# Layer-norm gain and bias divided between GpSimd and Vector by token half, with the final output-projection and FFN slabs and the first FFN weight split rescheduled around it

A Trainium2 kernel in raw Bass, reviewed for correctness before it was run.

## The reference

~~~python
import math
import jax, jax.numpy as jnp
from jax import lax
import numpy as np
D_MODEL = 2048
BATCH = 1
SEQ = 256
DEPTH = 1
MIX_WIDTH = D_MODEL
RWKV_WIDTH = MIX_WIDTH // 2
RWKV_HEAD_DIM = 64
RWKV_HEADS = RWKV_WIDTH // RWKV_HEAD_DIM
DECAY_LORA = max(32, int(round(1.8 * RWKV_WIDTH ** 0.5 / 32)) * 32)
AAA_LORA = max(32, int(round(1.8 * RWKV_WIDTH ** 0.5 / 32)) * 32)
GATE_LORA = max(32, int(round(0.6 * RWKV_WIDTH ** 0.8 / 32)) * 32)
RWKV_COLS = 3 * RWKV_WIDTH + DECAY_LORA + AAA_LORA + GATE_LORA
DIFF_WIDTH = MIX_WIDTH - RWKV_WIDTH
DIFF_HEAD_DIM = 64
DIFF_V_DIM = 2 * DIFF_HEAD_DIM
DIFF_HEADS = DIFF_WIDTH // DIFF_V_DIM
DIFF_COLS = 3 * DIFF_WIDTH
IN_COLS = RWKV_COLS + DIFF_COLS
D_FF = 4 * D_MODEL
ROPE_THETA = 10000.0
Q_BLOCK = 128
LN_EPS = 1e-5
RWKV_GN_EPS = 64e-5
SUBLN_EPS = 1e-5
DEEPNORM_ALPHA = (2 * DEPTH) ** 0.25
DEEPNORM_BETA = (8 * DEPTH) ** -0.25
kernel_name = "hymba_rwkv7_diffattn_deepnorm"
def _layer_norm(x, gain, bias):
    xf = x.astype(jnp.float32)
    mean = xf.mean(-1, keepdims=True)
    var = jnp.square(xf - mean).mean(-1, keepdims=True)
    return ((xf - mean) * lax.rsqrt(var + LN_EPS) * gain + bias).astype(x.dtype)
def _token_shift(p):
    return jnp.pad(p, ((0, 0), (1, 0), (0, 0)))[:, :-1]
def _rwkv7_mixer(proj, mu, w0, w_up, a0, a_up, g_up, k_k, k_a, r_k, gn_gain, gn_bias):
    B, S, _ = proj.shape
    H, N = RWKV_HEADS, RWKV_HEAD_DIM
    p = proj.astype(jnp.float32)
    mixed = p + (_token_shift(p) - p) * mu
    splits = [RWKV_WIDTH, 2 * RWKV_WIDTH, 3 * RWKV_WIDTH,
              3 * RWKV_WIDTH + DECAY_LORA, 3 * RWKV_WIDTH + DECAY_LORA + AAA_LORA]
    r, k, v, w_d, a_d, g_d = jnp.split(mixed, splits, axis=-1)
    w = -jax.nn.softplus(-(w0 + jnp.tanh(w_d) @ w_up)) - 0.5
    decay = jnp.exp(-jnp.exp(w))
    a = jax.nn.sigmoid(a0 + a_d @ a_up)
    g = jax.nn.sigmoid(g_d) @ g_up
    heads = lambda t: t.reshape(B, S, H, N)
    kk = heads(k * k_k)
    kk = kk / jnp.maximum(jnp.sqrt(jnp.sum(jnp.square(kk), -1, keepdims=True)), 1e-12)
    k = k * (1.0 + (a - 1.0) * k_a)
    r_h, k_h, v_h, w_h, a_h = heads(r), heads(k), heads(v), heads(decay), heads(a)
    def step(state, inp):
        r_t, w_t, k_t, v_t, kk_t, a_t = inp
        sa = jnp.einsum('bhij,bhj->bhi', state, -kk_t)
        state = (state * w_t[..., None, :]
                 + sa[..., :, None] * (kk_t * a_t)[..., None, :]
                 + v_t[..., :, None] * k_t[..., None, :])
        return state, jnp.einsum('bhij,bhj->bhi', state, r_t)
    xs = tuple(jnp.moveaxis(t, 1, 0) for t in (r_h, w_h, k_h, v_h, kk, a_h))
    _, y = lax.scan(step, jnp.zeros((B, H, N, N), jnp.float32), xs)
    y = jnp.moveaxis(y, 0, 1)
    mean = y.mean(-1, keepdims=True)
    var = jnp.square(y - mean).mean(-1, keepdims=True)
    y = ((y - mean) * lax.rsqrt(var + RWKV_GN_EPS)).reshape(B, S, RWKV_WIDTH) * gn_gain + gn_bias
    bonus = (jnp.sum(r_h * k_h * r_k, -1, keepdims=True) * v_h).reshape(B, S, RWKV_WIDTH)
    return ((y + bonus) * g).astype(proj.dtype)
def _rotary_tables(positions):
    inv_freq = ROPE_THETA ** (-jnp.arange(0, DIFF_HEAD_DIM, 2, dtype=jnp.float32) / DIFF_HEAD_DIM)
    ang = positions.astype(jnp.float32)[..., None] * inv_freq
    return jnp.cos(ang)[:, :, None, None, :], jnp.sin(ang)[:, :, None, None, :]
def _apply_rotary(t, cos, sin):
    t1, t2 = jnp.split(t.astype(jnp.float32), 2, axis=-1)
    return jnp.concatenate([t1 * cos - t2 * sin, t2 * cos + t1 * sin], -1)
def _diff_attention(proj, cos, sin, lq1, lk1, lq2, lk2, subln_gain, lambda_init):
    B, S, _ = proj.shape
    H, d = DIFF_HEADS, DIFF_HEAD_DIM
    q, k, v = jnp.split(proj, [DIFF_WIDTH, 2 * DIFF_WIDTH], axis=-1)
    q = _apply_rotary(q.reshape(B, S, H, 2, d), cos, sin).transpose(0, 2, 3, 1, 4)
    k = _apply_rotary(k.reshape(B, S, H, 2, d), cos, sin).transpose(0, 2, 3, 1, 4)
    v = v.reshape(B, S, H, DIFF_V_DIM).transpose(0, 2, 1, 3).astype(jnp.float32)
    lam = (jnp.exp(jnp.sum(lq1.astype(jnp.float32) * lk1))
           - jnp.exp(jnp.sum(lq2.astype(jnp.float32) * lk2)) + lambda_init)
    scale = d ** -0.5
    key_pos = jnp.arange(S)
    def query_block(i):
        start = i * Q_BLOCK
        qb = lax.dynamic_slice_in_dim(q, start, Q_BLOCK, axis=3)
        s = jnp.einsum('bhcqd,bhckd->bhcqk', qb, k) * scale
        q_pos = start + jnp.arange(Q_BLOCK)
        s = jnp.where(key_pos[None, :] <= q_pos[:, None], s, -1e30)
        p = jax.nn.softmax(s, axis=-1)
        attn = p[:, :, 0] - lam * p[:, :, 1]
        return jnp.einsum('bhqk,bhkd->bhqd', attn, v)
    out = lax.map(query_block, jnp.arange(S // Q_BLOCK))
    out = out.transpose(1, 0, 3, 2, 4).reshape(B, S, H, DIFF_V_DIM)
    out = out * lax.rsqrt(jnp.square(out).mean(-1, keepdims=True) + SUBLN_EPS) * subln_gain
    out = out * (1.0 - lambda_init)
    return out.reshape(B, S, DIFF_WIDTH).astype(proj.dtype)
def setup_inputs(seed: int = 0) -> dict:
    key = jax.random.key(seed)
    ks = jax.random.split(key, 26)
    L = DEPTH
    def nrm(k, shape, scale):
        return jax.random.normal(k, shape, jnp.float32) * scale
    col_scale = np.ones((IN_COLS,), np.float32)
    col_scale[2 * RWKV_WIDTH:3 * RWKV_WIDTH] = DEEPNORM_BETA
    col_scale[RWKV_COLS + 2 * DIFF_WIDTH:] = DEEPNORM_BETA
    x = nrm(ks[0], (BATCH, SEQ, D_MODEL), 1.0)
    positions = jnp.tile(jnp.arange(SEQ, dtype=jnp.int32)[None, :], (BATCH, 1))
    w_in = nrm(ks[1], (L, D_MODEL, IN_COLS), D_MODEL ** -0.5) * jnp.asarray(col_scale)
    mu_shift = jax.random.uniform(ks[2], (L, RWKV_COLS), jnp.float32)
    rwkv_w0 = jax.random.uniform(ks[3], (L, RWKV_WIDTH), jnp.float32, -6.5, -1.5)
    rwkv_w_up = nrm(ks[4], (L, DECAY_LORA, RWKV_WIDTH), 0.5 * DECAY_LORA ** -0.5)
    rwkv_a0 = nrm(ks[5], (L, RWKV_WIDTH), 0.5)
    rwkv_a_up = nrm(ks[6], (L, AAA_LORA, RWKV_WIDTH), AAA_LORA ** -0.5)
    rwkv_g_up = nrm(ks[7], (L, GATE_LORA, RWKV_WIDTH), GATE_LORA ** -0.5)
    rwkv_k_k = 0.85 + nrm(ks[8], (L, RWKV_WIDTH), 0.05)
    rwkv_k_a = 1.0 + nrm(ks[9], (L, RWKV_WIDTH), 0.05)
    rwkv_r_k = nrm(ks[10], (L, RWKV_HEADS, RWKV_HEAD_DIM), 0.1)
    rwkv_gn_gain = 1.0 + nrm(ks[11], (L, RWKV_WIDTH), 0.05)
    rwkv_gn_bias = nrm(ks[12], (L, RWKV_WIDTH), 0.02)
    diff_lambda_q1 = nrm(ks[13], (L, DIFF_HEAD_DIM), 0.1)
    diff_lambda_k1 = nrm(ks[14], (L, DIFF_HEAD_DIM), 0.1)
    diff_lambda_q2 = nrm(ks[15], (L, DIFF_HEAD_DIM), 0.1)
    diff_lambda_k2 = nrm(ks[16], (L, DIFF_HEAD_DIM), 0.1)
    diff_subln_gain = 1.0 + nrm(ks[17], (L, DIFF_V_DIM), 0.05)
    w_out = nrm(ks[18], (L, MIX_WIDTH, D_MODEL), MIX_WIDTH ** -0.5 * DEEPNORM_BETA)
    ln1_gain = 1.0 + nrm(ks[19], (L, D_MODEL), 0.05)
    ln1_bias = nrm(ks[20], (L, D_MODEL), 0.02)
    w_ff1 = nrm(ks[21], (L, D_MODEL, D_FF), D_MODEL ** -0.5 * DEEPNORM_BETA)
    w_ff2 = nrm(ks[22], (L, D_FF, D_MODEL), D_FF ** -0.5 * DEEPNORM_BETA)
    ln2_gain = 1.0 + nrm(ks[23], (L, D_MODEL), 0.05)
    ln2_bias = nrm(ks[24], (L, D_MODEL), 0.02)
    return {
        'x': x, 'positions': positions, 'w_in': w_in, 'mu_shift': mu_shift,
        'rwkv_w0': rwkv_w0, 'rwkv_w_up': rwkv_w_up, 'rwkv_a0': rwkv_a0, 'rwkv_a_up': rwkv_a_up,
        'rwkv_g_up': rwkv_g_up, 'rwkv_k_k': rwkv_k_k, 'rwkv_k_a': rwkv_k_a, 'rwkv_r_k': rwkv_r_k,
        'rwkv_gn_gain': rwkv_gn_gain, 'rwkv_gn_bias': rwkv_gn_bias,
        'diff_lambda_q1': diff_lambda_q1, 'diff_lambda_k1': diff_lambda_k1,
        'diff_lambda_q2': diff_lambda_q2, 'diff_lambda_k2': diff_lambda_k2,
        'diff_subln_gain': diff_subln_gain, 'w_out': w_out,
        'ln1_gain': ln1_gain, 'ln1_bias': ln1_bias, 'w_ff1': w_ff1, 'w_ff2': w_ff2,
        'ln2_gain': ln2_gain, 'ln2_bias': ln2_bias,
    }
def reference(x, positions, w_in, mu_shift, rwkv_w0, rwkv_w_up, rwkv_a0, rwkv_a_up,
              rwkv_g_up, rwkv_k_k, rwkv_k_a, rwkv_r_k, rwkv_gn_gain, rwkv_gn_bias,
              diff_lambda_q1, diff_lambda_k1, diff_lambda_q2, diff_lambda_k2,
              diff_subln_gain, w_out, ln1_gain, ln1_bias, w_ff1, w_ff2, ln2_gain, ln2_bias):
    cos, sin = _rotary_tables(positions)
    for l in range(DEPTH):
        lambda_init = 0.8 - 0.6 * math.exp(-0.3 * l)
        proj = x @ w_in[l]
        y_rwkv = _rwkv7_mixer(proj[..., :RWKV_COLS], mu_shift[l], rwkv_w0[l], rwkv_w_up[l],
                              rwkv_a0[l], rwkv_a_up[l], rwkv_g_up[l], rwkv_k_k[l], rwkv_k_a[l],
                              rwkv_r_k[l], rwkv_gn_gain[l], rwkv_gn_bias[l])
        y_diff = _diff_attention(proj[..., RWKV_COLS:], cos, sin, diff_lambda_q1[l],
                                 diff_lambda_k1[l], diff_lambda_q2[l], diff_lambda_k2[l],
                                 diff_subln_gain[l], lambda_init)
        mix = jnp.concatenate([y_rwkv, y_diff], axis=-1) @ w_out[l]
        x = _layer_norm(DEEPNORM_ALPHA * x + mix, ln1_gain[l], ln1_bias[l])
        h = jnp.square(jax.nn.relu(x @ w_ff1[l])) @ w_ff2[l]
        x = _layer_norm(DEEPNORM_ALPHA * x + h, ln2_gain[l], ln2_bias[l])
    return x
_drawn_inputs = setup_inputs
def setup_inputs(seed=0):
    import zlib
    import numpy as np
    out = dict(_drawn_inputs(seed))
    spreads = {}
    factors = {'rwkv_w_up': 8.0,
     'rwkv_k_k': 29.387,
     'rwkv_k_a': 5.435,
     'rwkv_gn_gain': 6.133,
     'rwkv_gn_bias': 28.647,
     'diff_lambda_q1': 3.738,
     'diff_lambda_k1': 5.661,
     'diff_lambda_q2': 3.682,
     'diff_lambda_k2': 5.097,
     'diff_subln_gain': 4.336,
     'ln1_bias': 2.854,
     'ln2_bias': 2.838}
    for name, (base, spread) in spreads.items():
        noise = np.random.default_rng([zlib.crc32(name.encode()), seed]).standard_normal(out[name].shape)
        drawn = base * np.exp(spread * noise) if base else spread * noise
        out[name] = __import__('jax').numpy.asarray(drawn.astype(out[name].dtype))
    for name, factor in factors.items():
        out[name] = (out[name] * factor).astype(out[name].dtype)
    return out
~~~

## The kernel before

This version passed the check below.

Parts that the change does not touch are left out, as marked.

~~~python
import math
from contextlib import ExitStack
import numpy as np
import concourse.bass as bass
from concourse import mybir
ALU = mybir.AluOpType
ACT = mybir.ActivationFunctionType
F32 = mybir.dt.float32
F32R = mybir.dt.float32r
I32 = mybir.dt.int32
AX_X = mybir.AxisListType.X
P = 128
D = 2048
S = 256
TT_ = S // P
DFF = 4 * D
RW = D // 2
HD = 64
NB = RW // P
DH = 8
KT = D // P
C = 64
NC = S // C
LORA_W, LORA_A, LORA_G = 64, 64, 160
RCOLS = 3 * RW + LORA_W + LORA_A + LORA_G
ALPHA = 2.0 ** 0.25
LAMBDA_INIT = 0.8 - 0.6 * math.exp(-0.3 * 0)
LN_EPS, GN_EPS, SUB_EPS = 1e-5, 64e-5, 1e-5
DECAY = math.exp(-0.5)
NEG = -1e30
UNITS = 32
SLAB = 2048
G_LORA, N_LORA = 0, 3
G_MIX = G_LORA + N_LORA
N_QK = 8
N_MIX = 3 * RW // 256 + N_QK
PER = 5
G_VD = G_MIX + 2 * N_MIX
G_OUT = G_VD + 8
# ... lines 40 to 42 left out
G_END = G_FF2 + DFF // P
NST, NHL = 4, 2
V_MU, V_KK, V_KA, V_RK, V_A0, V_GG, V_GB, V_SG, V_INVF, V_SIGN, V_GNEPS, V_SUBEPS, V_LNEPS = (
    0, 27, 35, 43, 51, 59, 67, 75, 76, 77, 78, 79, 80)
V_IN = 81
V_OMMU, V_OMKA, V_G08 = 81, 108, 116
V_ALL = 120
C_SU, C_IU, C_SL, C_ID, C_BD, C_ONE = 0, 128, 256, 384, 512, 640
C_SMALL = 768
C_LEV, C_M1T = 768, 768 + 6 * 128
C_ATT = C_M1T + 128
C_ALL = C_ATT + 384
# ... lines 55 to 74 left out
def build(nc, t):
    ctx = ExitStack()
    with ctx:
        BASE, SL_BYTES = 16512, 8192
        SMALL = BASE + 25 * SL_BYTES
# ... lines 80 to 83 left out
        def sem(name):
            return ctx.enter_context(nc.semaphore(name))
# ... lines 86 to 120 left out
        AT = at("AT", 8, [P, 16, P])
        TM = at("TM", 9, [P, 16, P])
        XM = at("XM", 10, [P, 16, P])
# ... lines 124 to 158 left out
        ps = ctx.enter_context(nc.psum_tensor("ps", [P, 8, 512], F32))
# ... lines 160 to 190 left out
            sem("level_done"))
        s_tr, s_trc = sem("transposed"), sem("transposed_copied")
        s_kb, s_kbm, s_z1p, s_z1 = sem("kb_products"), sem("kb_masked"), sem("z1_products"), sem("z1_ready")
        s_gm = sem("state_decay_masks")
        s_ks, s_zc, s_u, s_uc, s_sp, s_stm, s_st = (
            sem("state_term"), sem("z_ready"), sem("u_products"), sem("u_ready"), sem("state_products"),
            sem("state_sum"), sem("state_ready"))
        s_rb, s_rbm, s_y, s_yc = sem("read_products"), sem("read_masked"), sem("y_products"), sem("y_copied")
        s_mean, s_cen, s_gsq, s_var, s_sd, s_gn, s_gate, s_yg = (
            sem("gn_means"), sem("gn_centred"), sem("gn_squares"), sem("gn_vars"), sem("gn_roots"),
            sem("gn_step"), sem("gate_ready"), sem("rwkv_out_ready"))
        s_ahi, s_alo = sem("moving_hi_ready"), sem("moving_lo_ready")
        s_row, s_ln, s_std, s_rs, s_nrmq, s_gq, s_lnd, s_lnp, s_lnk = (
            sem("row_sums_ready"), sem("ln_moments"), sem("ln_roots"), sem("ln_scales"), sem("ln_normalised"),
            sem("ln_gained"), sem("ln_done_vector"), sem("ln_done_pool"), sem("ln_chain"))
        s_xt, s_x1h, s_x1l = sem("x1_transposed"), sem("x1_hi"), sem("x1_lo")
        s_relu, s_ff = sem("relu_ready"), sem("hidden_ready")
        block = ctx.enter_context(nc.Block())
        def col(v, n=0):
            return vec[:, v + n:v + n + 1]
        def vcol(v, blk):
            return vec[:, bass.ds(blk + v, 1)]
        def over(ap, n):
            return ap.unsqueeze(1).broadcast_to([ap.shape[0], n, ap.shape[1]])
        def f(ap):
            return ap.bitcast(F32)
        SU, IU, ID = cst[:, C_SU:C_SU + P], cst[:, C_IU:C_IU + P], cst[:, C_ID:C_ID + P]
        BD, ONE = cst[:, C_BD:C_BD + P], cst[:, C_ONE:C_ONE + P]
        M1, M1T = levc[:, 0, :], levc[:, 6, :]
        def banks(a, n=2, lo=0, hi=512):
            return ps[:, a:a + n, lo:hi]
        def units(g):
            return [(hp * 4 + b2 * 2 + a, hp, 2 * g + b2, a) for hp in range(2) for b2 in range(2) for a in range(TT_)]
        def quad(s):
            return [(4 * s + j, P * j, s % 2, 2 * (s // 2) + j // 2, j % 2) for j in range(4)]
        def TTm(u):
            return TTh[u // 16][:, u % 16, :]
        def unit(b, hp, a):
            return (b // 2) * 8 + hp * 4 + (b % 2) * 2 + a
        STEPS = [(half, lev, s) for half in range(2) for lev in range(6) for s in range(4)]
        PER_HEAD = len(STEPS) // DH
        def setups(n):
            return sum(lev == 0 for _, lev, _ in STEPS[:n + 1])
        def updates(n):
            return n + 1 - setups(n)
        def by_pool(n, a, q):
            return q % 2 == 0 and (n, a) != (0, 1)
        def ln_done(eng, n, a, q):
            before = [by_pool(*m) for m in np.ndindex(2, TT_, 4) if m <= (n, a, q)]
            if before[-1]:
                eng.wait_ge(s_lnp, sum(before))
            else:
                eng.wait_ge(s_lnd, len(before) - sum(before))
        def hr(hp):
            return slice(HD * hp, HD * hp + HD)
        def tok(a):
            return slice(P * a, P * a + P)
        @block.sync
        def _(sp):
            def slab(n, k, src):
                if not (isinstance(n, int) and n < NST):
                    sp.wait_ge(s_lo, n - (NST - 1))
                sp.dma_start(stage[k % NST][:, :], src).then_inc(s_stage[k % NST], 16)
            def slabs(base, first, last, src):
                with sp.Fori(first, last) as i:
                    for k in range(4):
                        slab(i * 4 + (base + k), base + k, src[bass.ds(i * 4 + k, 1), :, :])
            def x_piece(j):
# ... lines 259 to 272 left out
            for g in range(G_OUT // 4 * 4, G_OUT):
                slab(g, g, t["w_in"][g])
            sp.wait_ge(s_lo, G_OUT)
            sp.dma_start(amask[:, :], t["consts"][:, C_ATT:C_ATT + 3 * P]).then_inc(s_attc, 16)
            for j in range(4):
# ... lines 278 to 283 left out
            for g in range(G_OUT, G_OUT + 4):
                slab(g, g, t["w_out"][g - G_OUT])
            sp.dma_start(xres[:, :, :], t["x"].rearrange("(a p) d -> p a d", p=P)).then_inc(s_xres, 16)
            sp.dma_start(gain1[:, :], t["ln1_gain"].partition_broadcast(P)).then_inc(s_ln1c, 16)
            sp.dma_start(bias1[:, :], t["ln1_bias"].partition_broadcast(P)).then_inc(s_ln1c, 16)
            slabs(G_OUT + 4, 0, KT // 4 - 1, t["w_out"][4:, :, :])
            slabs(G_FF1, 0, N_FF1 // 2, t["w_ff1"])
            sp.dma_start(gain2[:, :], t["ln2_gain"].partition_broadcast(P)).then_inc(s_ln2c, 16)
            sp.dma_start(bias2[:, :], t["ln2_bias"].partition_broadcast(P)).then_inc(s_ln2c, 16)
            slabs(G_FF2, 0, DFF // P // 4, t["w_ff2"])
            for a in range(TT_):
                for q in range(4):
                    ln_done(sp, 1, a, q)
                    cols = slice(512 * q, 512 * q + 512)
                    sp.dma_start(t["out"][tok(a), cols], xres[:, a, cols]).then_inc(s_out, 16)
            sp.wait_ge(s_out, 16 * 4 * TT_)
        @block.tensor
        def _(pe):
            def mm(out, lhsT, rhs, start=True, stop=True):
                return pe.matmul(out, lhsT, rhs, start=start, stop=stop, skip_group_check=True)
            def halves_ready(g):
                pe.wait_ge(s_hi, g + 1)
                pe.wait_ge(s_lo, g + 1)
            def chunk(b0, g, k0, width=256, slabs=2, ready=None):
                kts = SLAB // width
                for s in range(slabs):
                    w = (k0 + s) % NHL
                    halves_ready(g + s)
                    for j in range(kts):
                        k = s * kts + j
                        if ready and k % 4 == 0:
                            pe.wait_ge(ready[0], ready[1] + k // 4)
                        for fb in range(width // P):
                            acc = ps[:, b0 + fb, 0:S]
                            cols = slice(j * width + fb * P, j * width + fb * P + P)
                            mm(acc, whi[w][:, cols], acthi[:, k, :], start=(k == 0), stop=False)
                            mm(acc, whi[w][:, cols], actlo[:, k, :], start=False, stop=False)
                            last = mm(acc, wlo[w][:, cols], acthi[:, k, :], start=False, stop=(k == KT - 1))
                    last.then_inc(s_used, 1)
            def rows(g, k0, n, first, last_):
                w, h = k0 % NHL, n % 2
                halves_ready(g)
                for a in range(TT_):
                    for q in range(4):
                        acc = ps[:, 4 * a + q, :]
                        cols = slice(512 * q, 512 * q + 512)
                        mm(acc, shi[h][:, tok(a)], whi[w][:, cols], start=first, stop=False)
                        mm(acc, slo[h][:, tok(a)], whi[w][:, cols], start=False, stop=False)
                        last = mm(acc, shi[h][:, tok(a)], wlo[w][:, cols], start=False, stop=last_)
                last.then_inc(s_used, 1)
            def last_rows(g, n):
                for m in range(2):
                    halves_ready(g + m)
                    pe.wait_ge(s_ahi, n + m + 1)
                    pe.wait_ge(s_alo, n + m + 1)
                for a in range(TT_):
                    for q in range(4):
                        acc = ps[:, 4 * a + q, :]
                        cols = slice(512 * q, 512 * q + 512)
                        for m in range(2):
                            w, h = (g + m) % NHL, (n + m) % 2
                            mm(acc, shi[h][:, tok(a)], whi[w][:, cols], start=False, stop=False)
                            mm(acc, slo[h][:, tok(a)], whi[w][:, cols], start=False, stop=False)
                            last = mm(acc, shi[h][:, tok(a)], wlo[w][:, cols], start=False, stop=(m == 1))
                        if (a, q) != (TT_ - 1, 3):
                            last.then_inc(s_row, 1)
                last.then_inc(s_used, 2)
            chunk(0, 0, 0, ready=(s_xlo, 1))
            chunk(2, 2, 2, width=128, slabs=1)
            pe.wait_ge(s_cst, 16)
            pe.wait_ge(s_lup, 32)
            pe.wait_ge(s_lora, 1)
            pe.wait_ge(s_vec, 1)
            for a in range(TT_):
                for q in range(2):
                    mm(ps[:, 4 + 2 * a + q, :], wt[:, tok(a)], wup[:, 512 * q:512 * q + 512]).then_inc(s_z, 1)
            for n in range(2 * NB):
                b, bk = n % NB, 4 + n % 4
                if n < 4:
                    pe.wait_ge(s_sig, n + 1)
                else:
                    pe.wait_ge(s_itemd, n - 3)
                if n < NB:
                    mm(ps[:, bk, 0:S], aup[64:128, P * b:P * b + P], wa[64:128, :]).then_inc(s_item, 1)
                else:
                    for a in range(TT_):
                        last = mm(ps[:, bk, 256 * a:256 * a + 256], sig[:, a, P * b:P * b + P],
# ... lines 371 to 384 left out
            for m in range(2):
                pe.wait_ge(s_free, 2 + N_MIX - 1 + m)
                for s in range(4):
# ... lines 388 to 390 left out
                    for j in range(4):
                        k = 4 * s + j
                        for a in range(TT_):
# ... lines 394 to 397 left out
                            last = mm(acc, acthi[:, k, tok(a)], wlo[w][:, cols], start=False, stop=(k == KT - 1))
                    last.then_inc(s_used, 1)
            def attention(h, part):
                if part == 0:
# ... lines 402 to 414 left out
                elif part == 4:
                    pe.wait_ge(s_atc, h + 1)
                    mm(ps[:, 7, 0:S], vd[:, 0, P * h:P * h + P], attT[:, 0:S], stop=False)
                    mm(ps[:, 7, P:S], vd[:, 1, P * h:P * h + P], attT[:, S:3 * P], start=False).then_inc(s_o, 1)
                elif part == 5:
                    pe.wait_ge(s_osq, h + 1)
# ... lines 421 to 454 left out
            for n in range(len(STEPS)):
# ... lines 456 to 458 left out
                attention(n // PER_HEAD, n % PER_HEAD)
            pe.wait_ge(s_upd, updates(len(STEPS) - 1))
            pe.wait_ge(s_ord, DH)
            for n in range(12):
# ... lines 463 to 575 left out
            gate(1)
            var(3)
            gate(2)
            gate(3)
            pe.wait_ge(s_yg, 4)
            pe.wait_ge(s_ydn, DH)
            for n in range(4):
                pe.wait_ge(s_ahi, n + 1)
                pe.wait_ge(s_alo, n + 1)
                rows(G_OUT + n, G_OUT + n, n, n == 0, False)
            with pe.Fori(1, KT // 4 - 1) as i:
                for k in range(4):
                    pe.wait_ge(s_ahi, i * 4 + (k + 1))
                    pe.wait_ge(s_alo, i * 4 + (k + 1))
                    rows(i * 4 + (G_OUT + k), G_OUT + k, k, False, False)
            for n in range(KT - 4, KT - 2):
                pe.wait_ge(s_ahi, n + 1)
                pe.wait_ge(s_alo, n + 1)
                rows(G_OUT + n, G_OUT + n, n, False, False)
            last_rows(G_OUT + KT - 2, KT - 2)
            for n in range(8):
                a, j = n // 4, n % 4
                ln_done(pe, 0, a, j)
                for q in range(4):
                    k = 4 * j + q
                    last = pe.transpose(ps[:, n, P * q:P * q + P], xres[:, a, P * k:P * k + P], ID)
                last.then_inc(s_xt, 1)
            pe.wait_ge(s_x1h, 4)
            chunk(0, G_FF1, G_FF1, ready=(s_x1l, 5))
            chunk(2, G_FF1 + 2, G_FF1 + 2)
            with pe.Fori(1, N_FF1 // 2) as i:
                for k in range(2):
                    pe.wait_ge(s_ff, i * 2 + (k - 1))
                    chunk(2 * k, i * 4 + (G_FF1 + 2 * k), G_FF1 + 2 * k)
            pe.wait_ge(s_ff, N_FF1)
            NF = DFF // P
            for n in range(4):
                pe.wait_ge(s_ahi, KT + n + 1)
                pe.wait_ge(s_alo, KT + n + 1)
                rows(G_FF2 + n, G_FF2 + n, n, n == 0, False)
            with pe.Fori(1, NF // 4 - 1) as i:
                for k in range(4):
                    pe.wait_ge(s_ahi, i * 4 + (KT + k + 1))
                    pe.wait_ge(s_alo, i * 4 + (KT + k + 1))
                    rows(i * 4 + (G_FF2 + k), G_FF2 + k, k, False, False)
            for n in range(NF - 4, NF - 2):
                pe.wait_ge(s_ahi, KT + n + 1)
                pe.wait_ge(s_alo, KT + n + 1)
                rows(G_FF2 + n, G_FF2 + n, n, False, False)
            last_rows(G_FF2 + NF - 2, KT + NF - 2)
        @block.scalar
        def _(act):
            def A(out, in_, func, **kw):
                return act.activation(out, in_, func, **kw)
            def hi(g, k0):
                act.wait_ge(s_stage[k0 % NST], (g - k0) * 4 + 16 * (k0 // NST + 1))
                if not (isinstance(g, int) and g < 2):
                    act.wait_ge(s_used, g - 1)
                A(whi[k0 % NHL][:, :], stage[k0 % NST][:, :], ACT.Copy).then_inc(s_hi, 1)
            def split(src, g, n, h):
                act.wait_ge(s_used, g - 1)
                A(shi[h][:, :], src, ACT.Copy).then_inc(s_ahi, 1)
            def x_hi(j):
                act.wait_ge(s_x[j], 16)
                A(acthi[:, 4 * j:4 * j + 4, :], xstage[:, 4 * j:4 * j + 4, :], ACT.Copy).then_inc(s_xhi, 1)
            x_hi(0)
            hi(0, 0)
            for j in range(1, 4):
                x_hi(j)
            hi(1, 1)
            hi(2, 2)
            act.wait_ge(s_vec, 1)
            act.wait_ge(s_used, 2)
            A(wa[:, :], ps[:, 0, 0:S], ACT.Copy, scale=col(V_OMMU, 24))
            A(sg[0][:, :], ps[:, 1, 0:S], ACT.Copy, scale=col(V_OMMU, 25)).then_inc(s_mix, 1)
            hi(3, 3)
            act.wait_ge(s_free, 1)
            A(wt[0:64, :], wa[0:64, :], ACT.Tanh).then_inc(s_lora, 1)
            act.wait_ge(s_used, 3)
            A(sg[1][:, :], ps[:, 2, 0:S], ACT.Copy, scale=col(V_OMMU, 26)).then_inc(s_mix, 1)
            A(sg[0][:, :], sg[0][:, :], ACT.Sigmoid).then_inc(s_lora, 1)
# ... lines 657 to 661 left out
            for n in range(2 * NB):
                b, bk = n % NB, 4 + n % 4
                act.wait_ge(s_item, n + 1)
                if n < NB:
                    A(bt[:, b, :], ps[:, bk, 0:S], ACT.Sigmoid, bias=col(V_A0, b)).then_inc(s_itemd, 1)
                else:
                    A(kr[:, b, :, :, :].rearrange("p a e q -> p (a e q)"), ps[:, bk, :], ACT.Exp, scale=-DECAY)
# ... lines 669 to 675 left out
            with act.Fori(0, NB // 4) as i:
                for jj in range(2):
                    for c in range(PER):
# ... lines 679 to 691 left out
                        hi(i * (4 * PER) + (k0 + 3), k0 + 3)
                        act.wait_ge(s_used, i * (4 * PER) + (k0 + 2))
                        if c < 3:
                            for fb in range(2):
# ... lines 696 to 707 left out
            for m in range(2):
                g = G_VD + 4 * m
                for s in range(2, 6):
                    if g + s < G_OUT:
                        hi(g + s, g + s)
                act.wait_ge(s_used, g + 4)
                act.wait_ge(s_rotd, N_QK)
                for a in range(TT_):
# ... lines 716 to 718 left out
            for h in range(DH):
# ... lines 720 to 733 left out
                if h:
                    act.wait_ge(s_ydn, h)
                A(oinv[:, :], ps[:, 6, 0:S], ACT.Sqrt, scale=1.0 / P, bias=col(V_SUBEPS)).then_inc(s_ord, 1)
            for n in range(12):
                act.wait_ge(s_tr, n + 1)
# ... lines 739 to 758 left out
            def rooted(g):
                act.wait_ge(s_var, g + 1)
                A(gsq[:, 2 * g:2 * g + 2, :].rearrange("p b q -> p (b q)"), ps[:, g, :], ACT.Sqrt, scale=1.0 / HD,
                  bias=col(V_GNEPS)).then_inc(s_sd, 1)
            copied(0)
            copied(1)
# ... lines 765 to 773 left out
            rooted(3)
            hi(G_OUT, G_OUT)
            act.wait_ge(s_yg, 4)
            act.wait_ge(s_gate, 4)
            act.wait_ge(s_ydn, DH)
            A(shi[0][:, :], yt[:, 0, :], ACT.Copy).then_inc(s_ahi, 1)
            with act.Fori(0, KT // 4 - 1) as i:
                for k in range(4):
                    hi(i * 4 + (G_OUT + k + 1), G_OUT + k + 1)
                    split(yt[:, bass.ds(i * 4 + (k + 1), 1), :].squeeze(1), i * 4 + (G_OUT + k + 1), None, (k + 1) % 2)
            for k in range(KT - 4, KT - 1):
                hi(G_OUT + k + 1, G_OUT + k + 1)
                split(yt[:, k + 1, :], G_OUT + k + 1, None, (k + 1) % 2)
            def root(n, a):
                act.wait_ge(s_ln, TT_ * n + a + 1)
                A(moments[a][:, 2:3], moments[a][:, 1:2], ACT.Sqrt, bias=col(V_LNEPS)).then_inc(s_std, 1)
            def normalise(n, a):
                act.wait_ge(s_rs, TT_ * n + a + 1)
                for q in range(4):
                    x = xres[:, a, 512 * q:512 * q + 512]
                    A(x, x, ACT.Identity, scale=moments[a][:, 2:3], bias=moments[a][:, 3:4]).then_inc(s_nrmq, 1)
            root(0, 0)
            normalise(0, 0)
            hi(G_FF1, G_FF1)
            root(0, 1)
            normalise(0, 1)
            for n in range(8):
                act.wait_ge(s_xt, n + 1)
                a, j = n // 4, n % 4
                A(acthi[:, 4 * j:4 * j + 4, tok(a)], ps[:, n, :].rearrange("p (k q) -> p k q", k=4), ACT.Copy
                  ).then_inc(s_x1h, 1)
            hi(G_FF1 + 1, G_FF1 + 1)
            def ff1(i, k, last=False):
                k0 = G_FF1 + 2 * k
                hi(i * 4 + (k0 + 2), k0 + 2)
                if not last:
                    hi(i * 4 + (k0 + 3), k0 + 3)
                act.wait_ge(s_used, i * 4 + (k0 + 2))
                A(hid[:, bass.ds(i * 4 + 2 * k, 2), :], ps[:, 2 * k:2 * k + 2, 0:S], ACT.Relu).then_inc(s_relu, 1)
            with act.Fori(0, N_FF1 // 2 - 1) as i:
# ... lines 814 to 817 left out
            act.wait_ge(s_ff, 1)
            A(shi[0][:, :], hid[:, 0, :], ACT.Copy).then_inc(s_ahi, 1)
            NF = DFF // P
            act.wait_ge(s_ff, N_FF1)
# ... lines 822 to 832 left out
        def _(dve):
            TTn, TS, STT = dve.tensor_tensor, dve.tensor_scalar, dve.scalar_tensor_tensor
            def lo(g, k0):
                dve.wait_ge(s_hi, g + 1)
                if not (isinstance(g, int) and g < 2):
                    dve.wait_ge(s_used, g - 1)
                TTn(wlo[k0 % NHL][:, :], stage[k0 % NST][:, :], f(whi[k0 % NHL][:, :]), ALU.subtract
                    ).then_inc(s_lo, 1)
            def mix(out, acc, mu):
                return STT(out[:, 1:S], acc[:, 0:S - 1], mu, out[:, 1:S], ALU.mult, ALU.add)
            def x_lo(j):
# ... lines 844 to 864 left out
            MAGIC = 1.5 * 2 ** 23
# ... lines 866 to 880 left out
            dve.wait_ge(s_tab, 1)
            TS(angt[2][:, :], angt[2][:, :], -1.0, math.pi / 2, ALU.mult, ALU.add).then_inc(s_ang, 1)
            dve.wait_ge(s_sin, 1)
            TS(sinb[:, :], sinb[:, :], col(V_SIGN), None, ALU.mult).then_inc(s_tab, 1)
# ... lines 885 to 891 left out
            with dve.Fori(0, NB // 4) as i:
                for jj in range(2):
# ... lines 894 to 897 left out
                    K, R, V, E = pair(krv), pair(krv, NB), pair(krv, 2 * NB), i * 10 + 5 * jj
                    for c in range(PER):
                        m, k0 = PER * jj + c, G_MIX + 2 * (PER * jj + c)
                        p0 = 2 * (m % 2)
                        if c == 1:
# ... lines 903 to 907 left out
                            dve.wait_ge(s_free, i * (2 * PER) + (PER * jj + 3))
                            TTn(pair(ki), K, pair(ki), ALU.mult).then_inc(s_ew, 1)
                        if c == 2:
                            dve.wait_ge(s_ew, E + 2)
# ... lines 912 to 931 left out
                        if c == 4:
                            dve.wait_ge(s_bon, i * 2 + (jj + 1))
                            dve.wait_ge(s_free, i * (2 * PER) + (PER * jj + 5))
                            TTn(R, V, ps[:, 6 + jj, :].rearrange("p (b q) -> p b q", b=2), ALU.mult).then_inc(s_bonv, 1)
                        lo(i * (4 * PER) + (k0 + 3), k0 + 3)
                        if c < 3:
# ... lines 938 to 943 left out
                        else:
                            n = 2 * jj + c - 3
                            dve.wait_ge(s_rotc, i * 4 + (n + 1))
                            out = qk[:, bass.ds(i * 8 + 2 * n, 2), :]
                            TTn(out, ps[:, p0:p0 + 2, 0:S], over(cosb[:, :], 2), ALU.mult).then_inc(s_free, 1)
                            TTn(rot[:, :, :], rot[:, :, :], over(sinb[:, :], 2), ALU.mult).then_inc(s_rotm, 1)
                            dve.wait_ge(s_rotm, i * 4 + (n + 1))
                            dve.wait_ge(s_free, i * (2 * PER) + (m + 3))
                            TTn(out, out, rot[:, :, :], ALU.add).then_inc(s_rotd, 1)
            for g in range(G_VD + 2, G_OUT):
                lo(g, g)
            dve.wait_ge(s_attc, 80)
            for j in range(2):
                dve.tensor_tensor_reduce(lamt[:, j, :], lamv[:, 2 * j, :], lamv[:, 2 * j + 1, :], 1.0, 0.0,
                                         ALU.mult, ALU.add, lam[:, j:j + 1]).then_inc(s_lamd, 1)
            dve.wait_ge(s_lame, 1)
            TTn(lam[:, 2:3], lam[:, 1:2], lam[:, 0:1], ALU.subtract).then_inc(s_lamd, 1)
            dve.wait_ge(s_lamd, 3)
            TS(lam[:, 3:4], lam[:, 2:3], LAMBDA_INIT, None, ALU.subtract).then_inc(s_lamd, 1)
# ... lines 963 to 1001 left out
            def level_x(n):
# ... lines 1003 to 1007 left out
                if lev == 0:
                    STT(TM[:, u, :], ab, -1.0, over(M1, 4), ALU.mult, ALU.mult)
                    STT(uh[:, u, :], bb, -1.0, over(M1T, 4), ALU.mult, ALU.mult)
                    TTn(AT[:, u, :], bb, over(SU, 4), ALU.mult).then_inc(s_xm, 1)
                else:
                    TTn(XM[:, u, :], ab, over(levc[:, lev, :], 4), ALU.mult).then_inc(s_xm, 1)
            def level_t(n):
                half, lev, s = STEPS[n]
# ... lines 1016 to 1022 left out
                if lev < 5:
                    TTn(tm, tm, ab, ALU.subtract)
                    TTn(tt, tt, bb, ALU.subtract).then_inc(s_upd, 1)
                else:
                    TTn(tt, bb, tt, ALU.subtract).then_inc(s_upd, 1)
            dve.wait_ge(s_levc, 16)
            level_x(0)
# ... lines 1030 to 1048 left out
            for c in range(NC):
# ... lines 1050 to 1059 left out
                for G in range(2):
# ... lines 1061 to 1063 left out
                    if c == 0:
                        TTn(st[1][:, bs, :], pp, gm[0][:, bs, :], ALU.mult).then_inc(s_st, 1)
                    else:
                        TTn(st[c + 1][:, bs, :], pp, st[c][:, bs, :], ALU.add).then_inc(s_stm, 1)
                        dve.wait_ge(s_stm, 2 * (c - 1) + G + 1)
                        TTn(st[c + 1][:, bs, :], st[c + 1][:, bs, :], gm[c][:, bs, :], ALU.mult).then_inc(s_st, 1)
                read(2 * c + 1)
            read(2 * NC - 1)
            def centred(g):
                y512 = yf[:, 2 * g:2 * g + 2, :].rearrange("p b q -> p (b q)")
                dve.wait_ge(s_mean, g + 1)
                STT(y512, ps[:, g, :], -1.0 / HD, y512, ALU.mult, ALU.add).then_inc(s_cen, 1)
            def finished(g):
                bl = slice(2 * g, 2 * g + 2)
                dve.wait_ge(s_sd, g + 1)
                dve.reciprocal(gsq[:, bl, :], gsq[:, bl, :]).then_inc(s_gn, 1)
                dve.wait_ge(s_gn, 3 * g + 1)
                TTn(yf[:, bl, :], yf[:, bl, :], gsq[:, bl, :], ALU.mult).then_inc(s_gn, 1)
                dve.wait_ge(s_gn, 3 * g + 2)
                for b in range(2 * g, 2 * g + 2):
# ... lines 1084 to 1099 left out
            def split(src, n, h, used):
                dve.wait_ge(s_ahi, n + 1)
                if used is not None:
                    dve.wait_ge(s_used, used)
                TTn(slo[h][:, :], src, f(shi[h][:, :]), ALU.subtract).then_inc(s_alo, 1)
            split(yt[:, 0, :], 0, 0, None)
            with dve.Fori(0, KT // 4 - 1) as i:
# ... lines 1107 to 1110 left out
            for k in range(KT - 4, KT - 1):
                lo(G_OUT + k + 1, G_OUT + k + 1)
                split(yt[:, k + 1, :], k + 1, (k + 1) % 2, G_OUT + k)
            chain = 0
            def link(ins):
# ... lines 1116 to 1118 left out
                dve.wait_ge(s_lnk, chain)
            def add_and_measure(n, a, q):
                if (a, q) == (TT_ - 1, 3):
                    dve.wait_ge(s_used, (G_FF1, G_END)[n])
                else:
                    dve.wait_ge(s_row, 7 * n + 4 * a + q + 1)
                x = xres[:, a, 512 * q:512 * q + 512]
                link(STT(x, x, ALPHA, ps[:, 4 * a + q, :], ALU.mult, ALU.add))
                return dve.bn_stats(stats[a][:, q, :], x)
            def scales(n, a, last):
                m = moments[a]
                link(last)
                dve.bn_aggr(m[:, 0:2], stats[a][:, :, :]).then_inc(s_ln, 1)
                dve.wait_ge(s_std, TT_ * n + a + 1)
                link(dve.reciprocal(m[:, 2:3], m[:, 2:3]))
                STT(m[:, 3:4], m[:, 0:1], -1.0, m[:, 2:3], ALU.mult, ALU.mult).then_inc(s_rs, 1)
            def gained(n, a, q, gain, bias):
                x, cols = xres[:, a, 512 * q:512 * q + 512], slice(512 * q, 512 * q + 512)
                dve.wait_ge(s_nrmq, 8 * n + 4 * a + q + 1)
                TTn(x, x, gain[:, cols], ALU.mult).then_inc(s_gq, 1)
                if not by_pool(n, a, q):
                    dve.wait_ge(s_gq, 8 * n + 4 * a + q + 1)
                    TTn(x, x, bias[:, cols], ALU.add).then_inc(s_lnd, 1)
            def layer_norm(n, gain, bias):
                for q in range(4):
                    last = add_and_measure(n, 0, q)
                scales(n, 0, last)
                for q in range(4):
                    gained(n, 0, q, gain, bias)
                    last = add_and_measure(n, 1, q)
                scales(n, 1, last)
                for q in range(4):
                    gained(n, 1, q, gain, bias)
            def x1_low(n):
                dve.wait_ge(s_x1h, n + 1)
                a, j = n // 4, n % 4
                TTn(actlo[:, 4 * j:4 * j + 4, tok(a)], ps[:, n, :].rearrange("p (k q) -> p k q", k=4),
                    f(acthi[:, 4 * j:4 * j + 4, tok(a)]), ALU.subtract).then_inc(s_x1l, 1)
            dve.wait_ge(s_xres, 16)
            dve.wait_ge(s_ln1c, 32)
            layer_norm(0, gain1, bias1)
            for n in range(8):
                x1_low(n)
            dve.wait_ge(s_lo, G_FF1 + 1)
            lo(G_FF1 + 1, G_FF1 + 1)
            def ff1(i, k, last=False):
                k0 = G_FF1 + 2 * k
                lo(i * 4 + (k0 + 2), k0 + 2)
                if not last:
                    lo(i * 4 + (k0 + 3), k0 + 3)
                dve.wait_ge(s_relu, i * 2 + (k + 1))
                h2 = hid[:, bass.ds(i * 4 + 2 * k, 2), :]
                TTn(h2, ps[:, 2 * k:2 * k + 2, 0:S], h2, ALU.mult).then_inc(s_ff, 1)
            with dve.Fori(0, N_FF1 // 2 - 1) as i:
                for k in range(2):
# ... lines 1174 to 1176 left out
            NF = DFF // P
# ... lines 1178 to 1189 left out
        def _(pool):
            PT = pool.tensor_tensor
            with pool.Fori(0, NB // 2) as j:
# ... lines 1193 to 1195 left out
                kt = kr[:, bass.ds(j * 2, 2), :, 0, :]
                pool.wait_ge(s_kk, j + 1)
                PT(bb, bb, kk, ALU.mult).then_inc(s_pl, 1)
                PT(kt, kt, kk.rearrange("p b (a q) -> p b a q", a=TT_), ALU.mult).then_inc(s_pl, 1)
                pool.wait_ge(s_pl, j * 4 + 2)
                PT(bb, bb, e, ALU.mult).then_inc(s_pl, 1)
                PT(kb_, kb_, e, ALU.mult).then_inc(s_pl, 1)
            for q in range(8):
                u = slice(4 * (q % 4), 4 * (q % 4) + 4)
                n = STEPS.index((q // 4, 0, q % 4))
                pool.wait_ge(s_xm, n + 1)
                PT(TM[:, u, :], TM[:, u, :], over(ID, 4), ALU.add)
                tt = TTh[q // 4][:, u, :]
                PT(tt, tt, over(ID, 4), ALU.add).then_inc(s_init, 1)
            for c in range(3):
                if c == 0:
                    pool.wait_ge(s_tr, 4)
                if c == 2:
                    pool.wait_ge(s_upd, updates(len(STEPS) - 1))
                PT(gm[c][:, :, :], over(BD, NB), gam[:, :, c:c + 1].broadcast_to([P, NB, P]), ALU.mult
                   ).then_inc(s_gm, 1)
            def biases(n, a, bias):
                for q in range(4):
                    if by_pool(n, a, q):
                        x = xres[:, a, 512 * q:512 * q + 512]
                        pool.wait_ge(s_gq, 8 * n + 4 * a + q + 1)
                        PT(x, x, bias[:, 512 * q:512 * q + 512], ALU.add).then_inc(s_lnp, 1)
            pool.wait_ge(s_ln1c, 32)
            biases(0, 0, bias1)
            pool.wait_ge(s_hi, G_FF1 + 1)
            PT(wlo[G_FF1 % NHL][:, :], stage[G_FF1 % NST][:, :], f(whi[G_FF1 % NHL][:, :]), ALU.subtract
               ).then_inc(s_lo, 1)
            pool.wait_ge(s_ln2c, 32)
            for a in range(TT_):
                biases(1, a, bias2)
OUT_SHAPE = (1, S, D)
def layout(inputs):
    a = {k: np.asarray(v) for k, v in inputs.items()}
    w_in = a["w_in"][0]
    def cut(w, c0, width, slabs):
        piece = w[:, c0:c0 + width].reshape(slabs, KT // slabs, P, width)
        return piece.transpose(0, 2, 1, 3).reshape(slabs, P, -1)
    slabs = [cut(w_in, 3 * RW, 256, 2), cut(w_in, RCOLS - P, P, 1)]
    for j in range(RW // 256):
        slabs += [cut(w_in, base + 256 * j, 256, 2) for base in (RW, 0, 2 * RW)]
        slabs += [cut(w_in, RCOLS + 256 * n, 256, 2) for n in (2 * j, 2 * j + 1)]
    slabs += [cut(w_in, RCOLS + 2 * RW + 512 * j, 512, 4) for j in range(2)]
    ff1 = np.concatenate([cut(a["w_ff1"][0], 256 * j, 256, 2) for j in range(N_FF1)])
    def blocks(v):
        return np.asarray(v).reshape(-1, P).T
    mu = a["mu_shift"][0]
    inv_freq = np.float32(10000.0) ** (-np.arange(0, HD, 2, dtype=np.float32) / np.float32(HD))
    vecs = np.concatenate([
        blocks(mu[RW:2 * RW]), blocks(mu[0:RW]), blocks(mu[2 * RW:3 * RW]),
# ... lines 1250 to 1253 left out
        np.tile(inv_freq, 4).reshape(P, 1).astype(np.float32),
        np.tile(np.repeat(np.array([-1.0, 1.0], np.float32), 32), 2).reshape(P, 1),
# ... lines 1256 to 1272 left out
def kernel(**inputs):
# ... lines 1274 to 1277 left out
    t = {n: nc.dram_tensor(n, a.shape, mybir.dt.from_np(a.dtype), kind="ExternalInput").ap()
         for n, a in arrays.items()}
    t["out"] = nc.dram_tensor("out", (S, D), F32, kind="ExternalOutput").ap()
# ... lines 1281 to 1284 left out
~~~

## The change

The tail of each layer norm is rebalanced. GpSimd applies gain and bias to token half 0, and Vector applies them to token half 1, so Vector can go straight from the statistics of half 0 to those of half 1. The special two-slab `last_rows` is folded into `rows` with an `each` flag that signals every finished bank. The high and low split of the first FFN weight slab is issued before the layer-norm work, so that it overlaps the last output-projection slab.

~~~diff
--- before.py
+++ after.py
@@ -202,8 +202,9 @@
         s_ahi, s_alo = sem("moving_hi_ready"), sem("moving_lo_ready")
         s_row, s_ln, s_std, s_rs, s_nrmq, s_gq, s_lnd, s_lnp, s_lnk = (
             sem("row_sums_ready"), sem("ln_moments"), sem("ln_roots"), sem("ln_scales"), sem("ln_normalised"),
             sem("ln_gained"), sem("ln_done_vector"), sem("ln_done_pool"), sem("ln_chain"))
+        s_pg = sem("ln_gained_pool")
         s_xt, s_x1h, s_x1l = sem("x1_transposed"), sem("x1_hi"), sem("x1_lo")
         s_relu, s_ff = sem("relu_ready"), sem("hidden_ready")
         block = ctx.enter_context(nc.Block())
         def col(v, n=0):
@@ -232,16 +233,10 @@
         def setups(n):
             return sum(lev == 0 for _, lev, _ in STEPS[:n + 1])
         def updates(n):
             return n + 1 - setups(n)
-        def by_pool(n, a, q):
-            return q % 2 == 0 and (n, a) != (0, 1)
         def ln_done(eng, n, a, q):
-            before = [by_pool(*m) for m in np.ndindex(2, TT_, 4) if m <= (n, a, q)]
-            if before[-1]:
-                eng.wait_ge(s_lnp, sum(before))
-            else:
-                eng.wait_ge(s_lnd, len(before) - sum(before))
+            eng.wait_ge((s_lnp, s_lnd)[a], 4 * n + q + 1)
         def hr(hp):
             return slice(HD * hp, HD * hp + HD)
         def tok(a):
             return slice(P * a, P * a + P)
@@ -319,9 +314,9 @@
                             mm(acc, whi[w][:, cols], acthi[:, k, :], start=(k == 0), stop=False)
                             mm(acc, whi[w][:, cols], actlo[:, k, :], start=False, stop=False)
                             last = mm(acc, wlo[w][:, cols], acthi[:, k, :], start=False, stop=(k == KT - 1))
                     last.then_inc(s_used, 1)
-            def rows(g, k0, n, first, last_):
+            def rows(g, k0, n, first, last_, each=False):
                 w, h = k0 % NHL, n % 2
                 halves_ready(g)
                 for a in range(TT_):
                     for q in range(4):
@@ -329,26 +324,11 @@
                         cols = slice(512 * q, 512 * q + 512)
                         mm(acc, shi[h][:, tok(a)], whi[w][:, cols], start=first, stop=False)
                         mm(acc, slo[h][:, tok(a)], whi[w][:, cols], start=False, stop=False)
                         last = mm(acc, shi[h][:, tok(a)], wlo[w][:, cols], start=False, stop=last_)
+                        if each and (a, q) != (TT_ - 1, 3):
+                            last.then_inc(s_row, 1)
                 last.then_inc(s_used, 1)
-            def last_rows(g, n):
-                for m in range(2):
-                    halves_ready(g + m)
-                    pe.wait_ge(s_ahi, n + m + 1)
-                    pe.wait_ge(s_alo, n + m + 1)
-                for a in range(TT_):
-                    for q in range(4):
-                        acc = ps[:, 4 * a + q, :]
-                        cols = slice(512 * q, 512 * q + 512)
-                        for m in range(2):
-                            w, h = (g + m) % NHL, (n + m) % 2
-                            mm(acc, shi[h][:, tok(a)], whi[w][:, cols], start=False, stop=False)
-                            mm(acc, slo[h][:, tok(a)], whi[w][:, cols], start=False, stop=False)
-                            last = mm(acc, shi[h][:, tok(a)], wlo[w][:, cols], start=False, stop=(m == 1))
-                        if (a, q) != (TT_ - 1, 3):
-                            last.then_inc(s_row, 1)
-                last.then_inc(s_used, 2)
             chunk(0, 0, 0, ready=(s_xlo, 1))
             chunk(2, 2, 2, width=128, slabs=1)
             pe.wait_ge(s_cst, 16)
             pe.wait_ge(s_lup, 32)
@@ -587,13 +567,12 @@
                 for k in range(4):
                     pe.wait_ge(s_ahi, i * 4 + (k + 1))
                     pe.wait_ge(s_alo, i * 4 + (k + 1))
                     rows(i * 4 + (G_OUT + k), G_OUT + k, k, False, False)
-            for n in range(KT - 4, KT - 2):
+            for n in range(KT - 4, KT):
                 pe.wait_ge(s_ahi, n + 1)
                 pe.wait_ge(s_alo, n + 1)
-                rows(G_OUT + n, G_OUT + n, n, False, False)
-            last_rows(G_OUT + KT - 2, KT - 2)
+                rows(G_OUT + n, G_OUT + n, n, False, n == KT - 1, each=(n == KT - 1))
             for n in range(8):
                 a, j = n // 4, n % 4
                 ln_done(pe, 0, a, j)
                 for q in range(4):
@@ -617,13 +596,12 @@
                 for k in range(4):
                     pe.wait_ge(s_ahi, i * 4 + (KT + k + 1))
                     pe.wait_ge(s_alo, i * 4 + (KT + k + 1))
                     rows(i * 4 + (G_FF2 + k), G_FF2 + k, k, False, False)
-            for n in range(NF - 4, NF - 2):
+            for n in range(NF - 4, NF):
                 pe.wait_ge(s_ahi, KT + n + 1)
                 pe.wait_ge(s_alo, KT + n + 1)
-                rows(G_FF2 + n, G_FF2 + n, n, False, False)
-            last_rows(G_FF2 + NF - 2, KT + NF - 2)
+                rows(G_FF2 + n, G_FF2 + n, n, False, n == NF - 1, each=(n == NF - 1))
         @block.scalar
         def _(act):
             def A(out, in_, func, **kw):
                 return act.activation(out, in_, func, **kw)
@@ -791,11 +769,11 @@
                 act.wait_ge(s_rs, TT_ * n + a + 1)
                 for q in range(4):
                     x = xres[:, a, 512 * q:512 * q + 512]
                     A(x, x, ACT.Identity, scale=moments[a][:, 2:3], bias=moments[a][:, 3:4]).then_inc(s_nrmq, 1)
+            hi(G_FF1, G_FF1)
             root(0, 0)
             normalise(0, 0)
-            hi(G_FF1, G_FF1)
             root(0, 1)
             normalise(0, 1)
             for n in range(8):
                 act.wait_ge(s_xt, n + 1)
@@ -1131,25 +1109,21 @@
                 dve.bn_aggr(m[:, 0:2], stats[a][:, :, :]).then_inc(s_ln, 1)
                 dve.wait_ge(s_std, TT_ * n + a + 1)
                 link(dve.reciprocal(m[:, 2:3], m[:, 2:3]))
                 STT(m[:, 3:4], m[:, 0:1], -1.0, m[:, 2:3], ALU.mult, ALU.mult).then_inc(s_rs, 1)
-            def gained(n, a, q, gain, bias):
-                x, cols = xres[:, a, 512 * q:512 * q + 512], slice(512 * q, 512 * q + 512)
-                dve.wait_ge(s_nrmq, 8 * n + 4 * a + q + 1)
+            def gained(n, q, gain, bias):
+                x, cols = xres[:, 1, 512 * q:512 * q + 512], slice(512 * q, 512 * q + 512)
+                dve.wait_ge(s_nrmq, 8 * n + 4 + q + 1)
                 TTn(x, x, gain[:, cols], ALU.mult).then_inc(s_gq, 1)
-                if not by_pool(n, a, q):
-                    dve.wait_ge(s_gq, 8 * n + 4 * a + q + 1)
-                    TTn(x, x, bias[:, cols], ALU.add).then_inc(s_lnd, 1)
+                dve.wait_ge(s_gq, 4 * n + q + 1)
+                TTn(x, x, bias[:, cols], ALU.add).then_inc(s_lnd, 1)
             def layer_norm(n, gain, bias):
+                for a in range(TT_):
+                    for q in range(4):
+                        last = add_and_measure(n, a, q)
+                    scales(n, a, last)
                 for q in range(4):
-                    last = add_and_measure(n, 0, q)
-                scales(n, 0, last)
-                for q in range(4):
-                    gained(n, 0, q, gain, bias)
-                    last = add_and_measure(n, 1, q)
-                scales(n, 1, last)
-                for q in range(4):
-                    gained(n, 1, q, gain, bias)
+                    gained(n, q, gain, bias)
             def x1_low(n):
                 dve.wait_ge(s_x1h, n + 1)
                 a, j = n // 4, n % 4
                 TTn(actlo[:, 4 * j:4 * j + 4, tok(a)], ps[:, n, :].rearrange("p (k q) -> p k q", k=4),
@@ -1213,22 +1187,22 @@
                 if c == 2:
                     pool.wait_ge(s_upd, updates(len(STEPS) - 1))
                 PT(gm[c][:, :, :], over(BD, NB), gam[:, :, c:c + 1].broadcast_to([P, NB, P]), ALU.mult
                    ).then_inc(s_gm, 1)
-            def biases(n, a, bias):
-                for q in range(4):
-                    if by_pool(n, a, q):
-                        x = xres[:, a, 512 * q:512 * q + 512]
-                        pool.wait_ge(s_gq, 8 * n + 4 * a + q + 1)
-                        PT(x, x, bias[:, 512 * q:512 * q + 512], ALU.add).then_inc(s_lnp, 1)
-            pool.wait_ge(s_ln1c, 32)
-            biases(0, 0, bias1)
             pool.wait_ge(s_hi, G_FF1 + 1)
             PT(wlo[G_FF1 % NHL][:, :], stage[G_FF1 % NST][:, :], f(whi[G_FF1 % NHL][:, :]), ALU.subtract
                ).then_inc(s_lo, 1)
+            def gained(n, gain, bias):
+                for q in range(4):
+                    x, cols = xres[:, 0, 512 * q:512 * q + 512], slice(512 * q, 512 * q + 512)
+                    pool.wait_ge(s_nrmq, 8 * n + q + 1)
+                    PT(x, x, gain[:, cols], ALU.mult).then_inc(s_pg, 1)
+                    pool.wait_ge(s_pg, 4 * n + q + 1)
+                    PT(x, x, bias[:, cols], ALU.add).then_inc(s_lnp, 1)
+            pool.wait_ge(s_ln1c, 32)
+            gained(0, gain1, bias1)
             pool.wait_ge(s_ln2c, 32)
-            for a in range(TT_):
-                biases(1, a, bias2)
+            gained(1, gain2, bias2)
 OUT_SHAPE = (1, S, D)
 def layout(inputs):
     a = {k: np.asarray(v) for k, v in inputs.items()}
     w_in = a["w_in"][0]
~~~

## The check

The check is the build for the chip, then a run in the instruction-level simulator with its race detector on. The run must end, and the outputs must be finite and agree with the reference within bounds. The ways it can end:

A. it passes
B. a data race: two accesses to the same memory (SBUF, PSUM or DRAM) that nothing orders, a PSUM bank conflict among them
C. a semaphore race: a wait that different increments can meet, or an increment or clear that is not ordered with a wait and can change what the wait sees
D. deadlock or hang: instructions wait on each other for ever, whether the build finds the cycle, the simulator stops, or the run times out
E. NaN or inf turns up in an output or on the way
F. wrong values: finite, but they differ from the reference by more than the check allows
G. a read of memory that was never written or still holds another tile's data, or an access out of bounds
H. the build refuses the kernel: no space, an operand or instruction that the hardware rules do not allow, or a check of the builder such as low-precision accumulation
I. the chip stops the program with an error

## The review, before the run

Constants first. `G_MIX` is 3, `N_MIX` is 20, `G_VD` is 43, `G_OUT` is 51 and `KT` is 16. `add_and_measure` treats `s_used` = `G_FF1` as the end of the output projection, so `G_FF1` = 67.

**Layer-norm counts.**
- `s_lnp` and `s_lnd` each get four increments per norm. `ln_done` waits for `4 * n + q + 1` on the one that belongs to `a`. Safe.
- `s_gq` and `s_pg` each have one incrementer and four increments per norm, matching their waits. Safe.
- `s_nrmq` counts eight per norm. GpSimd waits for `8n+q+1` and Vector for `8n+4+q+1`. Safe.
- `s_row` still gets seven increments per norm, and the eighth bank is covered by `s_used` at 67 or `G_END`. Safe.

**Buffers.**
- `xres` half 0 goes Scalar, `s_nrmq`, GpSimd multiply, `s_pg`, GpSimd add, `s_lnp`, PE or the output DMA. Safe.
- Layer 2's Vector read of half 0 follows through `s_lnp`, `s_xt` and `s_x1h`. Safe.
- Gain and bias reads on GpSimd wait for `s_ln1c` or `s_ln2c` at 32. Safe.

**PSUM.** Vector reads bank 4a+q after its `s_row` while PE has moved to the next bank. The transposes into banks 0–3 follow Vector's reads of those banks through `s_rs`, `s_nrmq` and `s_lnp`. The start and stop flags are unchanged in effect. Safe.

**Deadlock.** Scalar's `hi(67)` needs `s_used` ≥ 66, which PE reaches after slab 65. GpSimd's split needs only `s_hi` ≥ 68. Neither waits on the norm. No cycle found.

**Weight halves.** `whi[1]` and `wlo[1]` were last used by slab 65, and `s_used` ≥ 66 covers that. Safe.

**The order of increments on `s_lo`.** This semaphore has two incrementers: Vector through `lo`, and GpSimd for slab 67 only. A wait for 67 on it shows by itself that slab 66 is finished only if those increments come in slab order.

Before the change, two things gave that order. `last_rows` raised `s_used` from 65 to 67 in one step, after `halves_ready(66)` had seen `s_lo` ≥ 67. GpSimd also ran `biases(0, 0, bias1)` first, which waits on later Vector work. Vector's explicit `dve.wait_ge(s_lo, G_FF1 + 1)` orders the other side, before its `lo(68)`.

After the change:
- `rows(65)` increments `s_used` to 66, having waited only for `s_hi` ≥ 66, `s_lo` ≥ 66, `s_ahi` ≥ 15 and `s_alo` ≥ 15.
- Scalar's `hi(G_FF1, G_FF1)`, now before `root(0, 0)`, passes on `s_used` ≥ 66.
- GpSimd's split now comes before its norm work, waits only for `s_hi` ≥ 68, and increments `s_lo`.
- Vector's `lo(66)` waits for `s_hi` ≥ 67 and `s_used` ≥ 65, and increments `s_lo`.

No path orders Vector's `lo(66)` before GpSimd's increment. The fifteenth `s_alo` increment precedes `lo(66)` in Vector's stream, and Scalar does not wait on Vector's split of the last block.

PE at slab 66 is protected, since it waits for `s_alo` ≥ 16, which follows `lo(66)`. The sync engine is not. Slab 70 executes `sp.wait_ge(s_lo, n - (NST - 1))`, that is `s_lo` ≥ 67. Either Vector's `lo(66)` or GpSimd's slab 67 can supply that last count. Slab 70 overwrites `stage[2]`, which `lo(66)` reads. If GpSimd's increment came first, the DMA would overwrite live data.

By usual durations Vector finishes well ahead: its split is roughly 2.3 µs, while GpSimd must wait for the slab 65 matmuls, a Scalar copy and its own slower subtract. Values are therefore likely right in a run. A detector that follows ordering rather than timing should still report the ambiguous wait. The same defect could be reported as a race on `stage`, but the semaphore is the direct cause.

**Numerics.** The arithmetic and its order are the same in fp32. No NaN source, new tensor or illegal operand was found.

Least trusted place: GpSimd's `s_lo` increment for slab 67 against the sync engine's wait for 67.

A 0.18, B 0.12, C 0.62, D 0.03, E 0.01, F 0.02, G 0.01, H 0.01, I 0.00

Forecast: C.

## The result

The version failed with a semaphore race.

~~~text
SemaphoreRace: Pool (I-6967) increments semaphore 105:lo_ready from 67 to 68 and is not ordered after SP (I-7032)'s wait for it >= 67, which can be met by DVE (I-6574) (incremented it to 67) and also by this update: on hardware the wait may pass after either.
~~~

## The repair

A later version passed the same check. Against the failing version:

~~~diff
--- before.py
+++ after.py
@@ -1183,18 +1183,19 @@
                 PT(tt, tt, over(ID, 4), ALU.add).then_inc(s_init, 1)
             for c in range(3):
                 if c == 0:
                     pool.wait_ge(s_tr, 4)
                 if c == 2:
                     pool.wait_ge(s_upd, updates(len(STEPS) - 1))
                 PT(gm[c][:, :, :], over(BD, NB), gam[:, :, c:c + 1].broadcast_to([P, NB, P]), ALU.mult
                    ).then_inc(s_gm, 1)
             pool.wait_ge(s_hi, G_FF1 + 1)
+            pool.wait_ge(s_stage[(G_FF1 + 3) % NST], 16 * ((G_FF1 + 3) // NST + 1))
             PT(wlo[G_FF1 % NHL][:, :], stage[G_FF1 % NST][:, :], f(whi[G_FF1 % NHL][:, :]), ALU.subtract
                ).then_inc(s_lo, 1)
             def gained(n, gain, bias):
                 for q in range(4):
                     x, cols = xres[:, 0, 512 * q:512 * q + 512], slice(512 * q, 512 * q + 512)
                     pool.wait_ge(s_nrmq, 8 * n + q + 1)
                     PT(x, x, gain[:, cols], ALU.mult).then_inc(s_pg, 1)
                     pool.wait_ge(s_pg, 4 * n + q + 1)
                     PT(x, x, bias[:, cols], ALU.add).then_inc(s_lnp, 1)
~~~

## Why

**The fault.** `s_lo` counts finished low halves and has two incrementers. Vector's `lo` supplies almost every slab, and GpSimd supplies slab `G_FF1` alone. A wait for 67 shows that slab 66 is finished only if Vector's increment for slab 66 comes before GpSimd's for slab 67.

`G_OUT` is 51. With the 16 output slabs, and `add_and_measure` treating `s_used` = `G_FF1` as their end, `G_FF1` is 67.

The sync engine's wait comes from `sp.wait_ge(s_lo, n - (NST - 1))`. A wait for 67 means n = 70, which is k = 3 on the first trip of `slabs(G_FF1, 0, N_FF1 // 2, t["w_ff1"])`. It guards reuse of `stage[70 % 4]`, that is `stage[2]`, which also held slab 66. The intended 67th increment is Vector's `lo(66)`.

In the failing version GpSimd's increment depends on this chain:
- `pool.wait_ge(s_hi, G_FF1 + 1)` needs Scalar's `hi(G_FF1, G_FF1)`.
- That needs slab 67 staged and `s_used` ≥ 66, which `rows` raises after slab 65.
- For slab 65, PE waits only for `s_hi` ≥ 66, `s_lo` ≥ 66, `s_ahi` ≥ 15 and `s_alo` ≥ 15.
- Vector's fifteenth `s_alo` increment comes just before `lo(66)` in its stream.

So nothing places `lo(66)` before GpSimd's increment. With `s_lo` at 66, either one can bring it to 67. In the run Vector came first and GpSimd took the count from 67 to 68. The tool reports that the wait "may pass after either".

**What removed the order.** The earlier version had three guards, each sufficient, and the change took all of them away:
- `last_rows` waited in `halves_ready(g + m)` for slab 66 and raised `s_used` by 2, from 65 to 67. `s_used` ≥ 66 therefore followed `lo(66)`.
- Scalar issued `hi(G_FF1, G_FF1)` after `root(0, 0)`, whose `s_ln` increment comes after `lo(66)` in Vector's stream.
- GpSimd ran `biases(0, 0, bias1)` first, which waits on `s_gq`, also raised after `lo(66)`.

**The repair.** One line does the work: `pool.wait_ge(s_stage[(G_FF1 + 3) % NST], 16 * ((G_FF1 + 3) // NST + 1))`. With numbers, it waits for `s_stage[2]` ≥ 16 × 18 = 288. Slabs 2, 6, …, 70 are the first eighteen that use this buffer, so the wait means that slab 70 has landed.

Its DMA is issued only after the sync engine passes its wait for 67. GpSimd's increment therefore follows that wait, and only `lo(66)` can meet it. This is a cure, because a semaphore chain on the machine carries the order.

It adds no cycle. Slab 70 needs `lo(66)`, which needs `s_hi` ≥ 67 and `s_used` ≥ 65, and neither depends on GpSimd's split. Slab 74, the next on `stage[2]`, needs `s_lo` ≥ 71 and so cannot disturb the new wait.

The repair leaves the gain and bias division, `s_pg`, `s_gq`, the new `ln_done` and the `each` flag untouched. Their new counts have nothing to do with the message.

**Not settled.** The tool's exact rule is not shown. In the earlier version, which passed, no printed line orders the sync engine's wait before GpSimd's increment, so having Vector's increment first appears to be enough. On that reading `pool.wait_ge(s_lo, G_FF1)` before the split would also serve (not run). How often the wrong order would occur is not settled either.

## On a chip

It could do harm: if GpSimd's increment came before `lo(66)` had finished, slab 70 could overwrite `stage[2]` while `lo(66)` still needed it, and the low half of slab 66 would be wrong without any error. This rests on the code and on the Trainium skill's "Trainium Architecture — The Big Picture", which says that engines run in parallel and synchronize only through semaphores. In the run shown Vector came first, so the harm is possible but was not observed.

## The review in hindsight

The review was right on both the letter and the mechanism. The deciding step was to treat `s_lo` as a semaphore with two incrementers and to trace what GpSimd's increment depends on, ending in "No path orders Vector's `lo(66)` before GpSimd's increment." It then checked the two waits for 67 separately. PE was cleared through `s_alo` ≥ 16, and the sync engine's wait for slab 70 was left exposed, which is the wait that the tool names. Its expectation that Vector would finish first also matches the 67 to 68 step in the message.

One real flaw is small. "Before the change, two things gave that order" undercounts. The old place of `hi(G_FF1, G_FF1)` after `root(0, 0)` was a third guard, since `root` waits on `s_ln`, which Vector raises after `lo(66)`. The review mentions that move but not what it removed. Anyone restoring order would want to know that putting that line back also supplies the missing edge (not run).

## What to carry to other kernels

When two engines increment one counting semaphore, list every wait on it and show that the increments can only arrive in the order that the counts assume. When work is moved earlier, or one step of +2 is split into two steps of +1, ask which orderings the old position supplied by accident, and restore explicitly each one that some wait still relies on. A reader that gets the order from another semaphore, as PE does here through `s_alo`, does not protect a different reader such as a DMA-issuing engine that waits on the count alone.
